# A change to a kernel

A Trainium2 kernel in Tile. Each change is traced through the code before it is run; then its result is given, and at the end why.

## The inputs

From the reference program:

~~~python
D_MODEL = 1024
BATCH = 1
SEQ = 512
DEPTH = 2
N_A_LAYERS = DEPTH // 2
N_B_LAYERS = DEPTH - N_A_LAYERS
EPS = 1e-6
NEG_INF = -1e30
GDN_QK_HEADS = 8
GDN_V_HEADS = 16
GDN_HEAD_DIM = 128
GDN_QK_DIM = GDN_QK_HEADS * GDN_HEAD_DIM
GDN_V_DIM = GDN_V_HEADS * GDN_HEAD_DIM
GDN_CONV_DIM = 2 * GDN_QK_DIM + GDN_V_DIM
GDN_IN_DIM = GDN_CONV_DIM + GDN_V_DIM + 2 * GDN_V_HEADS
GDN_CONV_WIDTH = 4
GDN_CHUNK = 64
SWA_Q_HEADS = 16
SWA_KV_HEADS = 4
SWA_GROUP = SWA_Q_HEADS // SWA_KV_HEADS
SWA_HEAD_DIM = 64
SWA_WINDOW = 128
SWA_BLOCK = 128
REL_BUCKETS = 32
REL_MAX_DISTANCE = 128
D_FF = 2816
FFN_CONV_WIDTH = 3
kernel_name = 'hybrid_gdn_swa_yoco'
_drawn_inputs = setup_inputs
def setup_inputs(seed: int = 0) -> dict:
    key = jax.random.key(seed)
    ks = jax.random.split(key, 24)
    f32 = jnp.float32
    def nrm(k, shape, scale):
        return jax.random.normal(k, shape, f32) * scale
    def gain(k, shape):
        return 1.0 + 0.02 * jax.random.normal(k, shape, f32)
    dt = jnp.exp(jax.random.uniform(ks[5], (N_A_LAYERS, GDN_V_HEADS), f32,
                                    minval=math.log(1e-3), maxval=math.log(1e-1)))
    return {
        'x': nrm(ks[0], (BATCH, SEQ, D_MODEL), 1.0),
        'a_norm_w': gain(ks[1], (N_A_LAYERS, D_MODEL)),
        'a_w_in': nrm(ks[2], (N_A_LAYERS, D_MODEL, GDN_IN_DIM), D_MODEL ** -0.5),
        'a_conv_w': nrm(ks[3], (N_A_LAYERS, GDN_CONV_WIDTH, GDN_CONV_DIM), GDN_CONV_WIDTH ** -0.5),
        'a_a_log': jnp.log(jax.random.uniform(ks[4], (N_A_LAYERS, GDN_V_HEADS), f32,
                                              minval=1.0, maxval=16.0)),
        'a_dt_bias': dt + jnp.log(-jnp.expm1(-dt)),
        'a_out_norm_w': gain(ks[6], (N_A_LAYERS, GDN_HEAD_DIM)),
        'a_w_out': nrm(ks[7], (N_A_LAYERS, GDN_V_DIM, D_MODEL), GDN_V_DIM ** -0.5),
        'kv_norm_w': gain(ks[8], (D_MODEL,)),
        'w_kv': nrm(ks[9], (D_MODEL, 2 * SWA_KV_HEADS * SWA_HEAD_DIM), D_MODEL ** -0.5),
        'b_norm_w': gain(ks[10], (N_B_LAYERS, D_MODEL)),
        'b_w_q': nrm(ks[11], (N_B_LAYERS, D_MODEL, SWA_Q_HEADS * SWA_HEAD_DIM), D_MODEL ** -0.5),
        'b_sinks': nrm(ks[12], (N_B_LAYERS, SWA_Q_HEADS), 0.5),
        'b_w_o': nrm(ks[13], (N_B_LAYERS, SWA_Q_HEADS * SWA_HEAD_DIM, D_MODEL),
                     (SWA_Q_HEADS * SWA_HEAD_DIM) ** -0.5),
        'rel_bias_table': nrm(ks[14], (REL_BUCKETS, SWA_Q_HEADS), 0.5),
        'ffn_norm_w': gain(ks[15], (DEPTH, D_MODEL)),
        'ffn_w_up': nrm(ks[16], (DEPTH, D_MODEL, 2 * D_FF), D_MODEL ** -0.5),
        'ffn_conv_w': nrm(ks[17], (DEPTH, FFN_CONV_WIDTH, 2 * D_FF), FFN_CONV_WIDTH ** -0.5),
        'ffn_conv_b': nrm(ks[18], (DEPTH, 2 * D_FF), 0.02),
        'ffn_w_down': nrm(ks[19], (DEPTH, D_FF, D_MODEL), D_FF ** -0.5),
        'final_norm_w': gain(ks[20], (D_MODEL,)),
    }
def setup_inputs(seed=0):
    import zlib
    import numpy as np
    out = dict(_drawn_inputs(seed))
    spreads = {}
    factors = {'a_out_norm_w': 4.357,
     'kv_norm_w': 8.0,
     'b_norm_w': 8.0,
     'b_sinks': 64.0,
     'ffn_norm_w': 2.879,
     'ffn_conv_b': 3.022,
     'final_norm_w': 8.722}
    for name, (base, spread) in spreads.items():
        noise = np.random.default_rng([zlib.crc32(name.encode()), seed]).standard_normal(out[name].shape)
        drawn = base * np.exp(spread * noise) if base else spread * noise
        out[name] = jnp.asarray(drawn.astype(out[name].dtype))
    for name, factor in factors.items():
        out[name] = (out[name] * factor).astype(out[name].dtype)
    return out
~~~

## The kernel

This version passes the check below. Parts that the changes do not touch are left out, as marked.

~~~python
from contextlib import ExitStack
import concourse.bass as bass
import concourse.tile as tile
from concourse import mybir
from concourse.masks import make_identity
from concourse._compat import with_exitstack
F32 = mybir.dt.float32
F32R = mybir.dt.float32r
BF16 = mybir.dt.bfloat16
AF = mybir.ActivationFunctionType
ALU = mybir.AluOpType
AX = mybir.AxisListType
PSUM = bass.MemoryType.PSUM
DRAM = bass.MemoryType.DRAM
P = 128
T = 512
NC = T // P
D = 1024
KD = D // P
EPS = 1e-6
NEG = -1e30
HQK = 8
HV = 16
DFF = 2816
NF = DFF // P
ORDER = [
# ... lines 27 to 32 left out
SHIFT = {"R": 6, "B": -28, "g": -40, "K": -1, "N": 7, "C": -2, "P": -3}
# ... lines 34 to 60 left out
):
    nc = tc.nc
    V, S, G, PE, SP = nc.vector, nc.scalar, nc.gpsimd, nc.tensor, nc.sync
    cp = ctx.enter_context(tc.tile_pool(name="const", bufs=1))
    dp = ctx.enter_context(tc.tile_pool(name="scratch", bufs=1, space=DRAM))
    cnt = [0]
    def nm(s):
        cnt[0] += 1
        return f"{s}_{cnt[0]}"
    wpool = ctx.enter_context(tc.tile_pool(name="weights", bufs=1, side="right"))
    psum = ctx.enter_context(tc.tile_pool(name="ps", bufs=1, space=PSUM))
    BANKS = {"d": 3, "g": 2, "s": 2, "p": 1}
    main = ctx.enter_context(tc.tile_pool(name="main", bufs=1))
    PAIRS = {"sy": 4, "nt": 2, "kT": 2, "qT": 2, "at": 2, "ktok": 2, "vt": 2, "pz": 2, "m32": 1}
    ROWS = {
# ... lines 76 to 91 left out
    def row(tag, dt=F32, n=T):
        return main.tile([P, n], dt, tag=tag, bufs=ROWS[tag], name=nm(tag))
    def pair(tag, dt=F32):
        return main.tile([P, 2, T], dt, tag=tag, bufs=PAIRS[tag], name=nm(tag))
    def bank(tag):
        return psum.tile([P, T], F32, tag=tag, bufs=BANKS[tag], name=nm(tag))
    def const(shape, dt=F32, s="c"):
        return cp.tile(list(shape), dt, name=nm(s))
    def load_stage(w, r0, kt, c0):
        st = wpool.tile([P, 8, 256], F32, tag="stage", bufs=2, name=nm("stage"))
        SP.dma_start(st[:, :kt, :], tiles_of(w, r0, kt, c0))
        return st
    def tiles_of(w, r0, kt, c0):
        return w[r0 : r0 + kt * P, c0 : c0 + 256].rearrange("(k p) c -> p k c", p=P)
    def cast(st, kt, half, m=P):
        hi = wpool.tile([P, 8, P], F32R, tag="whi", bufs=3, name=nm("whi"))
        lo = wpool.tile([P, 8, P], F32R, tag="wlo", bufs=3, name=nm("wlo"))
        src = st[:, :kt, half * P : half * P + m]
        S.copy(hi[:, :kt, :m], src)
        V.tensor_tensor(lo[:, :kt, :m], src, hi[:, :kt, :m].bitcast(F32), op=ALU.subtract)
        return hi, lo
    def weights():
        return [wpool.tile([P, 8, P], F32R, tag=t, bufs=3, name=nm(t)) for t in ("whi", "wlo")]
    def cast_to(w, at, src):
        n = src.shape[1]
        hi, lo = [t[:, at : at + n, :] for t in w]
        S.copy(hi, src)
        V.tensor_tensor(lo, src, hi.bitcast(F32), op=ALU.subtract)
    def mm3(ps, w, kt, xh, xl, first=True, last=True, m=P):
        hi, lo = w
        for k in range(kt):
            PE.matmul(ps, hi[:, k, :m], xh[k], start=first and k == 0, stop=False)
            PE.matmul(ps, hi[:, k, :m], xl[k][:], start=False, stop=False)
            PE.matmul(ps, lo[:, k, :m], xh[k], start=False, stop=last and k == kt - 1)
    def split(src, hi, lo):
        S.copy(hi[:], src)
        V.tensor_tensor(lo[:], src, hi[:].bitcast(F32), op=ALU.subtract)
    def split_scaled(src, col, hi, lo):
        S.activation(hi[:], src, AF.Identity, scale=col)
        V.scalar_tensor_tensor(lo[:], src, col, hi[:].bitcast(F32), op0=ALU.mult, op1=ALU.subtract)
    xs = []
    for c in range(NC):
        xt = main.tile([P, D], F32, tag="sy", bufs=4, name=nm("xt"))
# ... lines 135 to 137 left out
    first = wpool.tile([P, 8, 256], F32, tag="stage", bufs=2, name=nm("stage"))
    for i in range(2):
        cs = slice(HQK * P + i * P, HQK * P + (i + 1) * P)
        SP.dma_start(first[:, :, i * P : (i + 1) * P], win[:, cs].rearrange("(k p) c -> p k c", p=P))
    held_stage = {HQK * P: first}
    ident = const([P, P], s="ident")
    make_identity(nc, ident[:])
    identr = const([P, P], F32R, s="identr")
    S.copy(identr[:], ident[:])
    ones = const([P, P], s="ones")
    V.memset(ones[:], 1.0)
# ... lines 149 to 153 left out
    def columns(parts, n, s, q=SP):
        st = row("acc", n=P)
        r = 0
        for ap in parts:
            k = ap.shape[0]
            q.dma_start(st[r : r + k, :], ap)
            r += k
        ps = bank("g")
        PE.transpose(ps[:, :n], st[:n, :], ident[:n, :n])
        t = const([P, n], s=s)
        V.tensor_copy(t[:], ps[:, :n])
        return t
# ... lines 166 to 177 left out
    NA, NFFN, NKV, NB, CB = 0, 8, 24, 32, 40
    for c in range(NC):
        junk = main.tile([P, D], F32, tag="nt", bufs=2, name=nm("junk"))
# ... lines 181 to 195 left out
    def conv_silu(ps, t, o):
        acc = row("acc")
        S.activation(acc[:], ps[:], AF.Identity, scale=cw_c[:, 96 + t : 97 + t])
        for d in range(1, 4):
            col = cw_c[:, 32 * (3 - d) + t : 32 * (3 - d) + t + 1]
            V.scalar_tensor_tensor(acc[:, d:], ps[:, : T - d], col, acc[:, d:], op0=ALU.mult, op1=ALU.add)
        S.activation(o, acc[:], AF.Silu)
        return o
    st = [{} for _ in range(4)]
    def project(c0, i):
        if c0 not in held_stage:
            held_stage[c0] = load_stage(win, 0, 8, c0)
        ps = bank("d")
        mm3(ps[:], cast(held_stage[c0], 8, i), KD, xh, xl)
        return ps
    def key_proj(g, i):
        if i == 0:
            st[g]["k"] = pair("kT")
        conv_silu(project(HQK * P + 256 * g, i), 8 + 2 * g + i, st[g]["k"][:, i, :])
    key_proj(0, 0)
    QKV = 2 * HQK * P + HV * P
    gst = wpool.tile([P, 8, 256], F32, tag="stage", bufs=2, name=nm("gst"))
# ... lines 218 to 230 left out
    R = row("sz")
# ... lines 232 to 242 left out
    for c in range(NC):
        cs = slice(c * P, (c + 1) * P)
        V.tensor_tensor_scan(R[32:48, cs], ones[32:48, 0:P], sp_r[32:48, cs], 0.0, op0=ALU.mult, op1=ALU.add)
    for c in range(NC):
        cs = slice(c * P, (c + 1) * P)
        V.tensor_scalar(
            R[64:80, cs], R[32:48, cs], -1.0, R[32:48, c * P + P - 1 : c * P + P], op0=ALU.mult, op1=ALU.add
        )
    gr = row("gr", F32R)[:, :]
    G.memset(gr.bitcast(F32), 0.0)
    S.copy(gr[0:16, :], R[32:48, :])
    ghi2 = row("sz", F32R)
    S.copy(ghi2[32:48, :], R[32:48, :])
    V.tensor_tensor(gr[32:48, :], R[32:48, :], ghi2[32:48, :].bitcast(F32), op=ALU.subtract)
    sk = const([P, 16], s="sk")
    G.memset(sk[:], 0.0)
    G.affine_select(sk[:], sk[:], pattern=[[-1, 16]], compare_op=ALU.not_equal, fill=1.0, base=0, channel_multiplier=1)
    G.affine_select(sk[:], sk[:], pattern=[[-1, 16]], compare_op=ALU.not_equal, fill=1.0, base=-32, channel_multiplier=1)
    skr = const([P, 16], F32R, s="skr")
    S.copy(skr[:], sk[:])
    mneg = row("acc", n=P)
    G.memset(mneg[:], 0.0)
# ... lines 265 to 273 left out
    mnegr = const([P, P], F32R, s="mnegr")
    S.copy(mnegr[:], mneg[:])
    gtp = bank("g")
    for c in range(NC):
        PE.transpose(gtp[:, c * 80 : c * 80 + 80], R[0:80, c * P : (c + 1) * P], ident[0:80, 0:80])
    gt = const([P, NC, 80], s="gt")
    S.copy(gt[:], gtp[:, 0 : NC * 80].rearrange("p (c r) -> p c r", c=NC))
    def hc(ap):
        return ap.rearrange("p c h -> p h c")
# ... lines 283 to 295 left out
    Xg = main.tile([P, 4, T], F32, tag="Xg", bufs=1, name="Xg")
# ... lines 297 to 306 left out
    nd = dp.tile([4, 4, NC, 4, 32, 32], F32, name="nd")
    td = dp.tile([4, 4, NC, 4, 32, 32], F32, name="td")
    od = dp.tile([4, P, NC, T], F32, name="od")
    zd = dp.tile([HV, P, T], F32, name="zd")
    yd = dp.tile([HV, P, T], F32, name="yd")
# ... lines 312 to 323 left out
    def key_norms(g):
        pr = slice(2 * g, 2 * g + 2)
        st[g]["kk"] = pair("m32")
        for i in range(2):
            kT = st[g]["k"][:, i, :]
            ps = bank("g")
            for c in range(NC):
                cs = slice(c * P, (c + 1) * P)
                PE.matmul(ps[:, cs], kT[:, cs], kT[:, cs], start=True, stop=True)
            S.copy(st[g]["kk"][:, i, :], ps[:])
            diag = row("va")
            d3 = diag[:].rearrange("p (c t) -> p c t", c=NC)
# ... lines 336 to 345 left out
        for i in range(2):
            hs = slice(4 * g + 2 * i, 4 * g + 2 * i + 2)
            V.tensor_tensor(
                brk[:, hs, :],
# ... lines 350 to 354 left out
    def key_products(g, i):
        st[g]["nt", i] = pair("nt")
        for j in range(2):
            hh = 2 * i + j
            h = 4 * g + hh
            ps = bank("g")
            PE.matmul(ps[:], skr[:, h : h + 1].to_broadcast([P, P]), gr, start=True, stop=False)
            PE.matmul(
                ps[:].rearrange("p (c t) -> p c t", c=NC),
                identr[:],
                mnegr[:].unsqueeze(1).to_broadcast([P, NC, P]),
                start=False,
                stop=True,
            )
            dt = row("dt")
            for c in range(NC):
                cs = slice(c * P, (c + 1) * P)
                S.activation(dt[:, cs], ps[:, cs], AF.Exp, bias=ngc[:, h, c : c + 1])
            d3 = dt[:].rearrange("p (c t) -> p c t", c=NC)
            V.tensor_tensor(d3, d3, brk[:, h, :].unsqueeze(2).to_broadcast([P, NC, P]), op=ALU.mult)
            nt = st[g]["nt", i][:, j, :]
            V.tensor_tensor(nt, st[g]["kk"][:, i, :], dt[:], op=ALU.mult)
            for b in range(4):
                bs = slice(32 * b, 32 * b + 32)
                SP.dma_start(
                    nd[g, hh, :, b, :, :].rearrange("n s c -> s n c"),
                    nt[bs, :].rearrange("p (n c) -> p n c", n=NC)[:, :, bs],
                )
            st[g]["dt", hh] = dt
    def query_proj(g, i):
        if i == 0:
            st[g]["q"] = pair("qT")
        conv_silu(project(256 * g, i), 2 * g + i, st[g]["q"][:, i, :])
    def query_norms(g):
        for i in range(2):
            ps = bank("g")
            junk = row("va")
            for c in range(NC):
                cs = slice(c * P, (c + 1) * P)
                PE.transpose(ps[:, cs], st[g]["q"][:, i, cs], ident[:])
                S.activation(junk[:, cs], ps[:, cs], AF.Square, accum_out=sse[:, 1, 2 * g + i, c : c + 1])
        pr = slice(2 * g, 2 * g + 2)
        V.tensor_scalar(sse[:, 1, pr, :], sse[:, 1, pr, :], EPS, None, op0=ALU.add)
    def query_products(g, i):
        pq = bank("g")
        for c in range(NC):
            cs = slice(c * P, (c + 1) * P)
            PE.matmul(pq[:, cs], st[g]["k"][:, i, cs], st[g]["q"][:, i, cs], start=True, stop=True)
        at = pair("at")
        for j in range(2):
            V.tensor_tensor(at[:, j, :], pq[:], st[g]["dt", 2 * i + j][:], op=ALU.mult)
            st[g]["at", 2 * i + j] = at[:, j, :]
    def key_tokens(g, i):
        ps = bank("g")
        for c in range(NC):
            cs = slice(c * P, (c + 1) * P)
            PE.transpose(ps[:, cs], st[g]["k"][:, i, cs], ident[:])
        kt = pair("ktok")
        for j in range(2):
            V.tensor_tensor(
                kt[:, j, :].rearrange("p (c t) -> p c t", c=NC),
                ps[:].rearrange("p (c t) -> p c t", c=NC),
                kap[:, 4 * g + 2 * i + j, :].unsqueeze(2).to_broadcast([P, NC, P]),
                op=ALU.mult,
            )
            st[g]["kt", 2 * i + j] = kt[:, j, :]
    def value_proj(g, hh):
        i, j = hh // 2, hh % 2
        v = row("va")
        conv_silu(project(2 * HQK * P + 512 * g + 256 * i, j), 16 + 4 * g + hh, v[:])
        if j == 0:
            st[g]["vt", i] = pair("vt")
        ps = bank("g")
        for c in range(NC):
            cs = slice(c * P, (c + 1) * P)
            PE.transpose(ps[:, cs], v[:, cs], ident[:])
        vt = st[g]["vt", i][:, j, :]
        for c in range(NC):
            cs = slice(c * P, (c + 1) * P)
            S.activation(vt[:, cs], ps[:, cs], AF.Copy, scale=nk[:, 2 * g + i, c : c + 1])
        st[g]["v", hh] = vt
    def solve(g, part):
        if part == 0:
            N = main.tile([64, 32, 32], F32, tag="sy", bufs=4, name=nm("sN"))
            Tm = main.tile([64, 32, 32], F32, tag="sy", bufs=4, name=nm("sT"))
            st[g]["N"], st[g]["T"] = N, Tm
            SP.dma_start(N[:], nd[g].rearrange("h n b s c -> (h n b) s c"))
            tf = Tm[:].rearrange("p a b -> p (a b)")
            G.memset(tf, 0.0)
            G.memset(tf[:, 0:1024:33], 1.0)
        N, Tm = st[g]["N"], st[g]["T"]
        for s in range(8 * part, min(8 * part + 8, 31)):
            n, m = 31 - s, s + 1
            tv = tmp6[0:64, : n * m].rearrange("p (a b) -> p a b", a=n)
            V.tensor_tensor(
                tv,
                N[:, s, s + 1 : 32].unsqueeze(2).to_broadcast([64, n, m]),
                Tm[:, s : s + 1, 0:m].to_broadcast([64, n, m]),
                op=ALU.mult,
            )
            V.tensor_tensor(Tm[:, s + 1 : 32, 0:m], Tm[:, s + 1 : 32, 0:m], tv, op=ALU.subtract)
        if part < 3:
            return
        SP.dma_start(td[g].rearrange("h n b s c -> (h n b) s c"), Tm[:])
        for b in range(4):
            bs = slice(32 * b, 32 * b + 32)
            SP.dma_start(
                Xg[bs, :, :].rearrange("p h (n j) -> p (h n) j", n=NC)[:, :, bs],
                td[g, :, :, b, :, :].rearrange("h n c j -> c (h n) j"),
            )
    def levels(g, pr):
        Yt = pair("sy")
        X = Xg[:, 2 * pr : 2 * pr + 2, :]
        V.transpose(Yt[:].rearrange("p h t -> p (h t)"), X.rearrange("p h t -> p (h t)"))
        y4 = Yt[:].rearrange("p h (n j) -> p (h n) j", n=NC)
        x4 = X.rearrange("p h (n j) -> p (h n) j", n=NC)
        n4 = st[g]["nt", pr][:].rearrange("p h (n j) -> p (h n) j", n=NC)
        z = pz[pr]
        p1, p2 = bank("s"), bank("p")
        for c in range(8):
            PE.matmul(p1[32:64, 32 * c : 32 * c + 32], n4[0:32, c, 32:64], x4[0:32, c, 0:32], start=True, stop=True)
        for c in range(8):
            PE.matmul(
                p2[96:128, 32 * c : 32 * c + 32], n4[64:96, c, 96:128], x4[64:96, c, 64:96], start=True, stop=True
            )
        S.copy(z[32:64, :], p1[32:64, 0:256])
        S.copy(z[96:128, :], p2[96:128, 0:256])
        p3, p4 = bank("s"), bank("p")
        for c in range(8):
            PE.matmul(
                p3[32:64, 32 * c : 32 * c + 32], y4[32:64, c, 32:64], z[32:64, 32 * c : 32 * c + 32], start=True, stop=True
            )
        for c in range(8):
            PE.matmul(
                p3[0:32, 32 * c : 32 * c + 32], z[32:64, 32 * c : 32 * c + 32], y4[32:64, c, 32:64], start=True, stop=True
            )
        for c in range(8):
            PE.matmul(
                p4[64:96, 32 * c : 32 * c + 32], z[96:128, 32 * c : 32 * c + 32], y4[96:128, c, 96:128], start=True, stop=True
            )
        blocks = lambda ps, r: ps[r : r + 32, 0:256].rearrange("p (n j) -> p n j", n=8)
        V.tensor_scalar(x4[32:64, :, 0:32], blocks(p3, 32), -1.0, None, op0=ALU.mult)
        V.tensor_scalar(y4[0:32, :, 32:64], blocks(p3, 0), -1.0, None, op0=ALU.mult)
        V.tensor_scalar(y4[64:96, :, 96:128], blocks(p4, 64), -1.0, None, op0=ALU.mult)
        p6 = bank("p")
        for c in range(8):
            PE.matmul(
                p6[64:128, 64 * c : 64 * c + 64], n4[0:64, c, 64:128], x4[0:64, c, 0:64], start=True, stop=True
            )
        p6s = tmp6
        S.copy(p6s[64:128, :], p6[64:128, :])
        p7 = bank("s")
        for c in range(8):
            PE.matmul(
                p7[0:64, 64 * c : 64 * c + 64],
                p6s[64:128, 64 * c : 64 * c + 64],
                y4[64:128, c, 64:128],
                start=True,
                stop=True,
            )
        yb = y4[0:64, :, 64:128]
        V.tensor_tensor(yb, yb, p7[0:64, :].rearrange("p (n j) -> p n j", n=8), op=ALU.subtract)
        st[g]["y", 2 * pr], st[g]["y", 2 * pr + 1] = Yt[:, 0, :], Yt[:, 1, :]
        G.memset(x4[32:64, :, 0:32], 0.0)
    def scan(g, c):
        w = st[g]
        S0 = w.get("S")
        cs = slice(c * P, (c + 1) * P)
        hj = [(h, slice(h * P, (h + 1) * P)) for h in range(4)]
        if c > 0:
            kS, qS = bank("s"), bank("s")
            for x, t in ((kS, w["k"]), (qS, w["q"])):
                for i in range(2):
                    si = slice(256 * i, 256 * i + 256)
                    PE.matmul(x[:, si], t[:, i, cs], S0[:, si], start=True, stop=True)
            rr, qe = row("rq"), row("rq")
            for h, js in hj:
                V.scalar_tensor_tensor(
                    rr[:, js],
                    kS[:, js],
                    negegc[:, 4 * g + h, c : c + 1],
                    w["v", h][:, cs],
                    op0=ALU.mult,
                    op1=ALU.add,
                )
            for h, js in hj:
                S.activation(qe[:, js], qS[:, js], AF.Copy, scale=egc[:, 4 * g + h, c : c + 1])
        pu = bank("s")
        for h, js in hj:
            PE.matmul(
                pu[:, js], w["y", h][:, cs], rr[:, js] if c > 0 else w["v", h][:, cs], start=True, stop=True
            )
        us = row("us")
        S.copy(us[:], pu[:])
        if c < NC - 1:
            pS = bank("p")
            for h, js in hj:
                PE.matmul(pS[:, js], w["kt", h][:, cs], us[:, js], start=True, stop=True)
            sn = row("S")
            if c == 0:
                V.tensor_copy(sn[:], pS[:])
            else:
                for h, js in hj:
                    V.scalar_tensor_tensor(
                        sn[:, js],
                        S0[:, js],
                        egl[:, 4 * g + h, c : c + 1],
                        pS[:, js],
                        op0=ALU.mult,
                        op1=ALU.add,
                    )
            w["S"] = sn
        po = bank("s")
        for h, js in hj:
            PE.matmul(po[:, js], w["at", h][:, cs], us[:, js], start=True, stop=True)
        ot = row("o")
        if c > 0:
            V.tensor_tensor(ot[:], qe[:], po[:], op=ALU.add)
        else:
            V.tensor_copy(ot[:], po[:])
        junk = qe if c > 0 else row("rq")
        for h, js in hj:
            S.activation(junk[:, js], ot[:, js], AF.Square, accum_out=sso[:, 4 * g + h, c : c + 1])
        SP.dma_start(od[g, :, c, :], ot[:])
    def out_norms(g):
        hs = slice(4 * g, 4 * g + 4)
        fs = f_c[:, hs, :].rearrange("p (i j) c -> p i j c", i=2)
        V.tensor_scalar(f_c[:, hs, :], sso[:, hs, :], 1.0 / P, None, op0=ALU.mult)
        for j in range(2):
            V.scalar_tensor_tensor(
                fs[:, :, j, :],
                sse[:, 1, 2 * g : 2 * g + 2, :],
                P * EPS,
                fs[:, :, j, :],
                op0=ALU.mult,
                op1=ALU.add,
            )
        S.activation(f_c[:, hs, :], f_c[:, hs, :], AF.Sqrt)
        V.reciprocal(f_c[:, hs, :], f_c[:, hs, :])
    def gate_proj(h):
        ps = project(QKV + 256 * (h // 2), h % 2)
        sz = row("sz")
        S.activation(sz[:], ps[:], AF.Silu)
        SP.dma_start(zd[h], sz[:])
    def gate(h):
# ... lines 600 to 604 left out
        for c in range(NC):
            cs = slice(c * P, (c + 1) * P)
            S.activation(ot[:, cs], ot[:, cs], AF.Copy, scale=f_c[:, h, c : c + 1])
        pt = bank("g")
# ... lines 609 to 612 left out
    rb = dp.tile([16, 384], F32, name="rb")
    sink = const([P, 16], s="sink")
    nsink = const([P, 16], s="nsink")
    def bias_rows():
        SP.dma_start(sink[:], b_sinks[0:1, :].to_broadcast([P, 16]))
        V.tensor_scalar(nsink[:], sink[:], -1.0, None, op0=ALU.mult)
        oh_t = row("gr")
        SP.dma_start(oh_t[0:32, 0:P], onehot)
        SP.dma_start(oh_t[0:32, P : P + 16], rel_bias_table)
        rp = bank("g")
        PE.matmul(rp[0:16, 0:P], oh_t[0:32, P : P + 16], oh_t[0:32, 0:P], start=True, stop=True)
        rv = row("zl")
        V.memset(rv[0:16, 0:384], NEG)
        V.tensor_copy(rv[0:16, P - 1 : 2 * P - 1], rp[0:16, 0:P])
        SP.dma_start(rb[:], rv[0:16, 0:384])
    JOBS = {
# ... lines 629 to 643 left out
    pos = 0
    for i, line in enumerate(ORDER):
        for word in line.split():
            a, n = word[0], [int(d) for d in word[1:]]
# ... lines 648 to 658 left out
    ROLES = {
# ... lines 660 to 667 left out
        "rstd": ["p6s"],
        "qh": ["rq"],
        "ql": ["S"],
        "Ta": ["o"],
        "Tb": ["rq"],
    }
    YROLE = ["kT", "qT", "nt", "nt", "sy", "sy", "kT", "qT", "sy", "sy", "at", "at", "ktok", "ktok", "vt", "vt"]
    turn = {}
    def nxt(role, tags):
        turn[role] = turn.get(role, -1) + 1
        return tags[turn[role] % len(tags)]
    def r2(role, dt=F32):
        return row(nxt(role, ROLES[role]), dt)
    def wide(role):
        return pair(nxt("wide", YROLE), F32R)
    yh, yl = [], []
    for h2 in range(HV // 2):
        a, b = wide("G"), wide("L")
        for j in range(2):
            yr = r2("u")
# ... lines 688 to 691 left out
    h4 = main.tile([P, 4, T], F32, tag="Xg", bufs=1, name="h4")
# ... lines 693 to 695 left out
    for m in range(KD):
# ... lines 697 to 700 left out
        for c in range(NC):
            PE.transpose(pt[:, c * P : (c + 1) * P], x3[:, c, :], ident[:])
        S.copy(hT[m], pt[:])
    for m2 in range(KD // 2):
        sts = [load_stage(a_w_out[0], 1024 * u, 8, 256 * m2) for u in range(2)]
# ... lines 706 to 712 left out
    def rstd_cols(h):
# ... lines 714 to 722 left out
        for c in range(NC):
            PE.matmul(ps[:, c : c + 1], acc[:, c * P : (c + 1) * P], onec, start=True, stop=True)
        rt = const([P, NC], s="rt")
        S.activation(rt[:], ps[:, 0:NC], AF.Sqrt, bias=epsc[:, 0:1], scale=1.0 / D)
        V.reciprocal(rt[:], rt[:])
        return rt
    def third_stage():
        return main.tile([P, 6, 256], F32, tag="st3", bufs=1, name=nm("st3"))
    def rstd_rows(h):
        rt = rstd_cols(h)
        dg = third_stage()[:, 0:2, :].rearrange("p k c -> p (k c)")
        V.tensor_tensor(
            dg[:].rearrange("p (c t) -> p c t", c=NC),
            ident[:].unsqueeze(1).to_broadcast([P, NC, P]),
            rt[:].unsqueeze(2).to_broadcast([P, NC, P]),
            op=ALU.mult,
        )
        ps = bank("g")
        PE.matmul(ps[:], ones[:], dg[:], start=True, stop=True)
        r = r2("rstd")
        S.copy(r[:], ps[:])
        return r
    def normed(h, off):
        xh, xl = [], []
        for k in range(KD):
            a, b = r2("xh", F32R), r2("xl", F32R)
            split_scaled(h[k], norm_c[:, off + k : off + k + 1], a, b)
            xh.append(a)
            xl.append(b)
        return xh, xl
    def ffn(l, h, last=False):
        wup, wdn = ffn_w_up[l], ffn_w_down[l]
        uh, ul = normed(h, NFFN + 8 * l)
        rs = rstd_rows(h)
        def tap(j, t):
            i = j * 2 * NF + t
            return fcw[l][:, i : i + 1] if i < 128 else onw_c[:, 4 * l + i - 128 : 4 * l + i - 127]
# ... lines 760 to 772 left out
        for t0, t1 in ((0, 12), (12, NF)):
# ... lines 774 to 792 left out
            for m2 in range(KD // 2):
                srcs = [tiles_of(wdn, (t0 + 2 * r[0]) * P, 2 * len(r), 256 * m2) for r in parts]
                sts = [down_stage(src) for src in srcs]
                if not (plain and m2 == KD // 2 - 1):
                    todo.append(seven_products(sts, srcs, parts, sevens, h_pairs[m2], m2 % 2))
# ... lines 798 to 805 left out
                def last_mm(ps, ws, ts, u):
                    r = parts[u]
                    for i, k in enumerate(range(2 * r[0], 2 * r[-1] + 2)):
                        (hi, lo), (xhi, xlo) = ws[u], xs2[k]
                        PE.matmul(ps, hi[:, i, :], xhi[:, ts], start=k == 0, stop=False)
                        PE.matmul(ps, hi[:, i, :], xlo[:, ts], start=False, stop=False)
                        PE.matmul(ps, lo[:, i, :], xhi[:, ts], start=False, stop=k == 2 * n - 1)
                ws = [cast(sts[u], 2 * len(parts[u]), 0) for u in range(2)]
                ps = bank("d")
                for u in range(2):
                    last_mm(ps[:], ws, slice(0, T), u)
                V.tensor_tensor(h[KD - 2], h[KD - 2], ps[:], op=ALU.add)
                ws = [cast(sts[u], 2 * len(parts[u]), 1) for u in range(2)]
                final(h, lambda ps, ts, u: last_mm(ps, ws, ts, u))
    HALF = [slice(0, 256), slice(256, 512)]
    def form_rows():
        for _ in range(len(YROLE)):
            w = wide("G")
            yield w[:, 0, :]
            yield w[:, 1, :]
        for tag in ("S", "S", "us", "f", "f", "f", "gr"):
            yield row(tag, F32R)[:]
        w = pair("m32", F32R)
        yield w[:, 0, :]
        yield w[:, 1, :]
        yield row("acc", F32R)[:]
    def forms(f0, f1, rows, plain):
        B11, B12, B21, B22 = f0[:, HALF[0]], f0[:, HALF[1]], f1[:, HALF[0]], f1[:, HALF[1]]
        ta, tb = r2("Ta"), r2("Tb")
        V.tensor_tensor(ta[:, HALF[0]], B12, B11, op=ALU.subtract)
        V.tensor_tensor(ta[:, HALF[1]], B22, ta[:, HALF[0]], op=ALU.subtract)
        V.tensor_tensor(tb[:, HALF[0]], B22, B12, op=ALU.subtract)
        V.tensor_tensor(tb[:, HALF[1]], B21, ta[:, HALF[1]], op=ALU.subtract)
        def parts(src, hi, lo):
            S.copy(hi, src)
            V.tensor_tensor(lo, src, hi.bitcast(F32), op=ALU.subtract)
            return hi, lo
        def halves(names, w):
            return {n: [t[:, HALF[i]] for t in w] for i, n in enumerate(names)}
        w1 = parts(f1[:], next(rows), next(rows))
        out = {"f1": w1, **halves(("B21", "B22"), w1)}
# ... lines 847 to 856 left out
    def down_stage(src):
        kt = src.shape[1]
        turns[0] += 1
        if turns[0] % 3 == 0:
            st = third_stage()
        else:
            st = wpool.tile([P, 8, 256], F32, tag="stage", bufs=2, name=nm("stage"))
        SP.dma_start(st[:, :kt, :], src)
        return st
    def seven_products(sts, srcs, parts, sevens, hp, odd):
        h11, h12, h21, h22 = [hp[:, i, HALF[u]] for i in range(2) for u in range(2)]
        n = len(sevens)
        def blocks(u):
            e, o = slice(0, 2 * len(parts[u]), 2), slice(1, 2 * len(parts[u]), 2)
            return sts[u][:, e, 0:P], sts[u][:, o, 0:P], sts[u][:, e, P : 2 * P], sts[u][:, o, P : 2 * P]
        def product(ps, w, at, form, u, first=True, step=2):
            for i, k in enumerate(parts[u]):
                hi, lo = sevens[k][form]
                wk = at + step * i
                kw = dict(skip_group_check=not first)
                PE.matmul(ps, w[0][:, wk, :], hi, start=first and k == 0, stop=False, **kw)
                PE.matmul(ps, w[0][:, wk, :], lo, start=False, stop=False, **kw)
                PE.matmul(ps, w[1][:, wk, :], hi, start=False, stop=k == n - 1, **kw)
        def add(dst, ps):
            V.tensor_tensor(dst, dst, ps, op=ALU.add)
        a, b, d, c = [bank(t)[:, 0:256] for t in ("d", "g", "s", "d" if odd else "p")]
        for u in range(2):
            A11, A12, A21, A22 = blocks(u)
            nk, end = len(parts[u]), u == 1
            V.tensor_tensor(A21, A21, A22, op=ALU.add)
            w = cast(sts[u], 2 * nk, 0)
            product(a, w, 0, "B11", u)
            if end:
                add(h11, a)
            product(b, w, 1, "B21", u)
            if end:
                add(h11, b)
            V.tensor_tensor(A11, A21, A11, op=ALU.subtract)
            V.tensor_tensor(A12, A12, A11, op=ALU.subtract)
            w = cast(sts[u], 2 * nk, 1)
            product(d, w, 0, "T1", u)
            if end:
                add(h22, d)
            product(c, w, 1, "T4", u)
            if end:
                add(h21, c)
            V.tensor_tensor(A22, A22, A11, op=ALU.subtract)
            yield
        e = bank("p" if odd else "g")[:, 0:256]
        w4 = weights()
        for u in range(2):
            w = cast(sts[u], 2 * len(parts[u]), 0)
            product(a, w, 0, "T2", u, first=False)
            product(d, w, 1, "B22", u, first=False)
            cast_to(w4, 4 * u, blocks(u)[3])
        add(hp.rearrange("p u (v t) -> p (u v) t", v=2)[:, 1:4, :], a.unsqueeze(1).to_broadcast([P, 3, 256]))
        add(h12, d)
        for u in range(2):
            product(e, w4, 4 * u, "T3", u, step=1)
        add(hp[:, 1, :].rearrange("p (u t) -> p u t", u=2), e.unsqueeze(1).to_broadcast([P, 2, 256]))
        yield
    def final(h, last_down):
        hw, acc = [], None
        for k in range(KD):
            t = r2("xh")
            hw.append(t)
            if k == KD - 1:
                break
            V.tensor_scalar(t[:], h[k], onw_c[:, 9 + k : 10 + k], None, op0=ALU.mult)
            sq = r2("sum" if acc is None else "hsq")
            S.activation(sq[:], h[k], AF.Square)
            if acc is None:
                acc = sq
            else:
                V.tensor_tensor(acc[:], acc[:], sq[:], op=ALU.add)
        def turned(hf, c, tag):
            pt = bank(tag)
            for k in range(4):
                PE.transpose(pt[:, k * P : (k + 1) * P], hw[4 * hf + k][:, c * P : (c + 1) * P], ident[:])
            return pt
        halves = [bank("d") for _ in range(2)]
        S.activation(warm[:], acc[:, 0:1], AF.Sqrt)
        front = [turned(0, c, t) for c, t in enumerate(["s", "s", "p", "g"])]
        h7, w7 = h[KD - 1], hw[KD - 1]
        sq7 = r2("hsq")
        rt = const([P, NC], s="rt")
        ts = [slice(0, 256), slice(256, 512)]
        def finish(u):
            cs = slice(2 * u, 2 * u + 2)
            S.activation(sq7[:, ts[u]], h7[:, ts[u]], AF.Square)
            V.tensor_scalar(w7[:, ts[u]], h7[:, ts[u]], onw_c[:, 16:17], None, op0=ALU.mult)
            V.tensor_tensor(acc[:, ts[u]], acc[:, ts[u]], sq7[:, ts[u]], op=ALU.add)
            back = [turned(1, 2 * u, "d"), turned(1, 2 * u + 1, "s" if u else "d")]
            ps = bank("g")
            for c in (2 * u, 2 * u + 1):
                PE.matmul(ps[:, c : c + 1], acc[:, c * P : (c + 1) * P], onec, start=True, stop=True)
            S.activation(rt[:, cs], ps[:, cs], AF.Sqrt, bias=epsc[:, 0:1], scale=1.0 / D)
            V.reciprocal(rt[:, cs], rt[:, cs])
            for c in (2 * u, 2 * u + 1):
                for hf, pt in enumerate((front[c], back[c % 2])):
                    y = r2("xl")
                    if hf:
                        S.activation(y[:], pt[:], AF.Copy, scale=rt[:, c : c + 1])
                    else:
                        V.tensor_scalar(y[:], pt[:], rt[:, c : c + 1], None, op0=ALU.mult)
                    SP.dma_start(out[0, c * P : (c + 1) * P, hf * T : (hf + 1) * T], y[:])
        def add(u):
            V.tensor_tensor(h7[:, ts[u]], h7[:, ts[u]], halves[u][:, 0:256], op=ALU.add)
        last_down(halves[0][:, 0:256], ts[0], 0)
        last_down(halves[0][:, 0:256], ts[0], 1)
        add(0)
        last_down(halves[1][:, 0:256], ts[1], 0)
        finish(0)
        last_down(halves[1][:, 0:256], ts[1], 1)
        add(1)
        finish(1)
    Vp = main.tile([P, NC, 256], F32, tag="m32", bufs=1, name="Vp")
    def attention(h):
        toep = rb[:]
        kbh = [wide("G") for g in range(4)]
        kbl = [wide("L") for g in range(4)]
        for a, b in zip(kbh, kbl):
            for t in (a, b):
                G.memset(t[0:64, 1, :].bitcast(F32), 0.0)
                G.memset(t[64:128, 0, :].bitcast(F32), 0.0)
        kxh, kxl = normed(h, NKV)
        rs = rstd_rows(h)
        for kv in range(2):
            st = load_stage(w_kv, 0, 8, 256 * kv)
            for i in range(2):
                ps = bank("d")
                mm3(ps[:], cast(st, 8, i), KD, kxh, kxl)
                f = r2("va")
                V.tensor_tensor(f[:], ps[:], rs[:], op=ALU.mult)
                if kv == 0:
                    for j in range(2):
                        g = 2 * i + j
                        src = f[64 * j : 64 * j + 64, :]
                        near, far = (slice(0, 64), slice(64, 128)) if j == 0 else (slice(64, 128), slice(0, 64))
                        hn_, hf_ = kbh[g][near, j, :], kbh[g][far, 1 - j, :]
                        S.copy(hn_, src)
                        S.copy(hf_, src)
                        V.tensor_tensor(kbl[g][near, j, :], src, hn_.bitcast(F32), op=ALU.subtract)
                        V.tensor_tensor(kbl[g][far, 1 - j, :], src, hn_.bitcast(F32), op=ALU.subtract)
                else:
                    pt = bank("g")
                    for c in range(NC):
                        PE.transpose(pt[:, c * P : (c + 1) * P], f[:, c * P : (c + 1) * P], ident[:])
                    S.copy(Vp[:, :, i * P : (i + 1) * P], pt[:].rearrange("p (c e) -> p c e", c=NC))
        qxh, qxl = normed(h, NB)
        stq = {}
        def query(p):
            if p % 2 == 0:
                stq[p // 2] = load_stage(b_w_q[0], 0, 8, 128 * p)
            bt = r2("u")
            b3 = bt[:].rearrange("p (j k) -> p j k", j=2)
            shifted = bass.AP(toep.tensor, toep.offset + 2 * p * 384, [[1, P], [384, 2], [1, 256]])
            SP.dma_start(b3, shifted)
            ps = bank("d")
            mm3(ps[:], cast(stq[p // 2], 8, p % 2), KD, qxh, qxl)
            qf = r2("va")
            V.scalar_tensor_tensor(qf[:], ps[:], 0.125, rs[:], op0=ALU.mult, op1=ALU.mult)
            qh, ql = r2("qh", F32R), r2("ql", F32R)
            split(qf[:], qh, ql)
            return qh, ql, b3
        def attend(p, qh, ql, b3):
            g = p // 2
            po = bank("p")
            for n in range(NC):
                ns = slice(n * P, (n + 1) * P)
                k0 = max(n - 1, 0) * P
                W = (n + 1) * P - k0
                sc = bank("s")
                s3 = sc[:, 0 : 2 * W].rearrange("p (j k) -> p j k", j=2)
                PE.matmul(s3, qh[:, ns], kbh[g][:, :, k0 : k0 + W], start=True, stop=False)
                PE.matmul(s3, qh[:, ns], kbl[g][:, :, k0 : k0 + W], start=False, stop=False)
                PE.matmul(s3, ql[:, ns], kbh[g][:, :, k0 : k0 + W], start=False, stop=True)
                e = r2("ga")
                e3 = e[:, 0 : 2 * W].rearrange("p (j k) -> p j k", j=2)
                V.tensor_tensor(e3, s3, b3[:, :, W - 1 :: -1], op=ALU.add)
                sm = cp.tile([P, 8], F32, tag="sm", bufs=6, name=nm("sm"))
                mx, ngm, den, es = sm[:, 0:2], sm[:, 2:4], sm[:, 4:6], sm[:, 6:8]
                V.tensor_reduce(mx, e3, axis=AX.X, op=ALU.max)
                V.scalar_tensor_tensor(ngm, mx, -1.0, nsink[:, 2 * p : 2 * p + 2], op0=ALU.mult, op1=ALU.min)
                V.tensor_tensor(es, sink[:, 2 * p : 2 * p + 2], ngm, op=ALU.add)
                S.activation(es, es, AF.Exp)
                for j in range(2):
                    S.activation(e3[:, j, :], e3[:, j, :], AF.Exp, bias=ngm[:, j : j + 1], accum_out=den[:, j : j + 1])
                V.tensor_tensor(den, den, es, op=ALU.add)
                V.reciprocal(den, den)
                for j in range(2):
                    if j == 1:
                        S.activation(e3[:, j, :], e3[:, j, :], AF.Copy, scale=den[:, j : j + 1])
                    else:
                        V.tensor_scalar(e3[:, j, :], e3[:, j, :], den[:, j : j + 1], None, op0=ALU.mult)
                pt = bank("g")
                nt = 2 * W // P
                for b in range(nt):
                    bs = slice(b * P, (b + 1) * P)
                    PE.transpose(pt[:, bs], e[:, bs], ident[:])
                pT = r2("pT")
                S.copy(pT[:, 0 : 2 * W], pt[:, 0 : 2 * W])
                for b in range(nt):
                    j, kb = b // (nt // 2), b % (nt // 2)
                    PE.matmul(
                        po[64 * j : 64 * j + 64, ns],
                        Vp[:, k0 // P + kb, 64 * g : 64 * g + 64],
                        pT[:, b * P : (b + 1) * P],
                        start=kb == 0,
                        stop=kb == nt // 2 - 1,
                    )
            if p % 2 == 0:
                at[:] = [wide("G"), wide("L")]
            a, b = at[0][:, p % 2, :], at[1][:, p % 2, :]
            split(po[:], a, b)
            return a, b
        ah, al, at = [], [], []
        qs = [query(0), query(1)]
        for p in range(8):
            a, b = attend(p, *qs[p])
            ah.append(a)
            al.append(b)
            if p + 2 < 8:
                qs.append(query(p + 2))
        for m2 in range(KD // 2):
            st = load_stage(b_w_o[0], 0, 8, 256 * m2)
            for j in range(2):
                m = 2 * m2 + j
                ps = bank("d")
                mm3(ps[:], cast(st, 8, j), KD, ah, al)
                V.tensor_tensor(h[m], h[m], ps[:], op=ALU.add)
    ffn(0, hT)
    attention(hT)
    ffn(1, hT, last=True)
_INS = [
    "x",
    "a_norm_w",
    "a_w_in",
    "a_conv_w",
    "a_a_log",
    "a_dt_bias",
    "a_out_norm_w",
    "a_w_out",
    "kv_norm_w",
    "w_kv",
    "b_norm_w",
    "b_w_q",
    "b_sinks",
    "b_w_o",
    "rel_bias_table",
    "ffn_norm_w",
    "ffn_w_up",
    "ffn_conv_w",
    "ffn_conv_b",
    "ffn_w_down",
    "final_norm_w",
]
_OUTS = [((1, T, D), "float32")]
_STARTS = list(range(16)) + [16, 19, 21, 24, 27, 31, 35, 40, 46, 52, 59, 67, 77, 87, 99, 113, 128]
def kernel(**inputs):
    import numpy as _np
    import concourse.bacc as _bacc
    import concourse.tile as _tile
    from concourse import mybir as _mybir
    from concourse.bass_utils import run_bass_kernel_spmd as _run
    nc = _bacc.Bacc("TRN2", target_bir_lowering=False, num_devices=1, dynamic_dma_scratch_size=1024)
    onehot = _np.zeros((32, P), _np.float32)
    for b in range(32):
        for d in range(_STARTS[b], _STARTS[b + 1]):
            onehot[b, d] = 1.0
    arrays, args = {}, []
    for name in _INS + ["onehot"]:
        a = onehot if name == "onehot" else _np.ascontiguousarray(inputs[name])
        arrays[f"in_{name}_dram"] = a
        args.append(nc.dram_tensor(f"in_{name}_dram", a.shape, _mybir.dt.from_np(a.dtype), kind="ExternalInput").ap())
    for i, (shape, dtype) in enumerate(_OUTS):
        dt = _mybir.dt.from_np(_np.dtype(dtype))
        args.append(nc.dram_tensor(f"out_{i}_dram", shape, dt, kind="ExternalOutput").ap())
    with _tile.TileContext(nc) as tc:
        kernel_body(tc, *args)
    r = _run(nc, [arrays], core_ids=[0])
    return r.results[0]["out_0_dram"]
~~~

## The check

Each version is built for the chip and then run in the instruction-level simulator with its race detector on. The run must end, and the outputs must be finite and agree with the reference within bounds. A version can fail by a data race, a semaphore race, a deadlock, NaN or inf, wrong values, a read of memory that it has not written, or a refusal by the build. The simulator fills memory that was never written with NaN and refuses most reads of bytes that still belong to an earlier tile. Tile gives a tile its slot at its first write; tiles of one tag take their slots in the order in which the code first writes them, while other ready work may be reordered; a deadlock over slots is found when the kernel is built.

## Change 1, to the kernel above

~~~diff
--- before.py
+++ after.py
@@ -973,12 +973,7 @@
     Vp = main.tile([P, NC, 256], F32, tag="m32", bufs=1, name="Vp")
     def attention(h):
         toep = rb[:]
-        kbh = [wide("G") for g in range(4)]
-        kbl = [wide("L") for g in range(4)]
-        for a, b in zip(kbh, kbl):
-            for t in (a, b):
-                G.memset(t[0:64, 1, :].bitcast(F32), 0.0)
-                G.memset(t[64:128, 0, :].bitcast(F32), 0.0)
+        kbh, kbl = [[w[:, i, :] for w in [wide(r) for _ in range(2)] for i in range(2)] for r in "GL"]
         kxh, kxl = normed(h, NKV)
         rs = rstd_rows(h)
         for kv in range(2):
@@ -993,11 +988,10 @@
                         g = 2 * i + j
                         src = f[64 * j : 64 * j + 64, :]
                         near, far = (slice(0, 64), slice(64, 128)) if j == 0 else (slice(64, 128), slice(0, 64))
-                        hn_, hf_ = kbh[g][near, j, :], kbh[g][far, 1 - j, :]
-                        S.copy(hn_, src)
-                        S.copy(hf_, src)
-                        V.tensor_tensor(kbl[g][near, j, :], src, hn_.bitcast(F32), op=ALU.subtract)
-                        V.tensor_tensor(kbl[g][far, 1 - j, :], src, hn_.bitcast(F32), op=ALU.subtract)
+                        S.copy(kbh[g][near, :], src)
+                        S.copy(kbh[g][far, :], src)
+                        for half in (near, far):
+                            V.tensor_tensor(kbl[g][half, :], src, kbh[g][near, :].bitcast(F32), op=ALU.subtract)
                 else:
                     pt = bank("g")
                     for c in range(NC):
@@ -1028,9 +1022,10 @@
                 W = (n + 1) * P - k0
                 sc = bank("s")
                 s3 = sc[:, 0 : 2 * W].rearrange("p (j k) -> p j k", j=2)
-                PE.matmul(s3, qh[:, ns], kbh[g][:, :, k0 : k0 + W], start=True, stop=False)
-                PE.matmul(s3, qh[:, ns], kbl[g][:, :, k0 : k0 + W], start=False, stop=False)
-                PE.matmul(s3, ql[:, ns], kbh[g][:, :, k0 : k0 + W], start=False, stop=True)
+                for i, (a, b) in enumerate(((qh, kbh), (qh, kbl), (ql, kbh))):
+                    for j in range(2):
+                        js = slice(64 * j, 64 * j + 64)
+                        PE.matmul(s3[:, j, :], a[js, ns], b[g][js, k0 : k0 + W], start=i == 0, stop=i == 2)
                 e = r2("ga")
                 e3 = e[:, 0 : 2 * W].rearrange("p (j k) -> p j k", j=2)
                 V.tensor_tensor(e3, s3, b3[:, :, W - 1 :: -1], op=ALU.add)
~~~

### Trace

**Step 1. The diff, hunk by hunk.**
- Hunk 1 replaces eight `wide` pairs and sixteen `G.memset` calls by one comprehension. It touches the pair tags of `YROLE`, the `"wide"` turn counter, and the shape of each `kbh[g]`/`kbl[g]`, now `[P, T]` instead of `[P, 2, T]`.
- Hunk 2 drops the index `j`/`1 - j` from the K copies. Both partition halves of one row of 512 columns are now filled, by two `S.copy` and two `V.tensor_tensor`.
- Hunk 3 replaces three 128-row matmuls by six 64-row matmuls. They write the two halves of `s3`, which lies in one bank of tag `"s"`.

**Step 2. Names and indices of hunk 1.** In `[[w[:, i, :] for w in [wide(r) for _ in range(2)] for i in range(2)] for r in "GL"]` the outer loop has two trips, so the unpacking into `kbh, kbl` fits. Each trip makes two pairs and four views. Entry g is half g % 2 of pair g // 2, so `kbh[0]` to `kbh[3]` are distinct bytes.

**Step 3. Does the shifted rotation cause a slot deadlock?** `wide` takes its turn with `nxt("wide", YROLE)`, whatever the role name. Attention drew 8 + 8 = 16 tags and now draws 4 + 8 = 12. The turn at entry depends on the omitted ffn code; taking position 0, the K tiles get kT, qT, nt, nt. The `at` pairs then get sy, sy at p=0, kT, qT at p=2, sy, sy at p=4 and at, at at p=6. No tag exceeds its count: kT 2 of 2, qT 2 of 2, nt 2 of 2, sy 4 of 4, at 2 of 2. Any other start draws 12 consecutive entries of a 16-entry cycle, in which each tag occurs exactly as often as it has slots, so attention cannot need more slots than exist. The later `form_rows` still draws one whole cycle; the attention tiles it displaces are last read in `mm3(ps[:], cast(st, 8, j), KD, ah, al)` or earlier. On the printed lines no cycle appears; the middle of ffn and `forms` is partly left out.

**Step 4. Who writes the bytes that the matmuls read, now that the memsets are gone?** For `kv == 0`, i=0, j=0: g=0, near is 0:64, far is 64:128. `S.copy(kbh[g][near, :], src)` and `S.copy(kbh[g][far, :], src)` fill all 128 partitions by 512 columns. For i=1, j=1: g=3, near is 64:128, far is 0:64, again both. The `for half in (near, far)` loop fills `kbl[g]` the same way. The zeros served only the 128-row contraction; rows `js` alone are now contracted. Nothing unwritten is read.

**Step 5. Operand legality in hunk 2.** Both SBUF inputs of the subtraction, `src` and `kbh[g][near, :]`, start at partition 64j. The Vector hazard of inputs in different quadrants therefore does not arise. Only the output's start differs for `far`.

**Step 6. The mathematics of hunk 3.** For n=0, k0=0 and W=128, so `s3` has two blocks of 128 columns. For n=1 to 3, W=256, the blocks are columns 0:256 and 256:512 and the whole 2 KiB bank is used. Head j's query lies in partitions 64j:64j+64, and `a[js, ns]` meets `b[g][js, ...]`. Shapes are [64,128] against [64,W], giving [128,W]: the intended products, if each sum accumulates alone.

**Step 7. Does each sum accumulate alone?** The issue order for one n is (i=0, j=0), (0,1), (1,0), (1,1), (2,0), (2,1), with `start=i == 0`. The Trainium skill, on PSUM, states that a matmul with the first flag clears the written-bits of the whole 2 KiB bank over the quadrants it writes, not just of its columns. All six matmuls write all four quadrants.
- (0,0) clears the bank, writes columns 0:W and sets their bits.
- (0,1) clears the bank again, including the bits of 0:W, then writes W:2W and sets those.
- (1,0), without the flag, finds the bits of 0:W clear and overwrites: `qh*kbh` of head 0 is lost.
- (1,1), (2,0) and (2,1) add.

Head j=0 ends with `qh*kbl + ql*kbh`, only the small correction terms. This holds for every n and p, on any schedule that keeps issue order. On a chip this fault alone would give finite and wrong values in the even heads. Heads with j=1 come out right.

**Step 8. Is issue order enough between j=0 and j=1?** Contracting rows 0:64 selects the upper row groups of the array, rows 64:128 the lower. The Trainium skill's TensorE page describes matmuls on distinct row groups running concurrently, with starts a few ns apart. Its PSUM page states that different row tiles may not access one PSUM bank at once, and that two TensorE writes from different row tiles of one tiling mode into one bank and quadrant raise the collision error.

Both writes go to the tile `sc = bank("s")`: one bank, all four quadrants, adjacent columns. Disjoint columns do not help, since the conflict goes by bank and quadrant. Which line could order them? Between (0,0) and (0,1) there is no reader and no other engine. Both are TensorE instructions, and Tile leaves such a pair with queue order only, which does not suffice across row tiles. No semaphore stands between them, nor between (0,1) and (1,0).

**Step 9. Contrast with other row-tiled places.** In `levels`, `p1` is fed by rows 0:32 and `p2` by rows 64:96, from separate tiles `bank("s"), bank("p")`. Both matmul sets into `p3` contract rows 32:64, and `p4` has rows 96:128 alone. In `attend`, `po` is split by output partitions but contracts all 128 rows. So hunk 3 is the only printed place with two row tiles in one PSUM tile, and it closes by nothing.

**Step 10. Remaining places.** The bias add reads `s3` after all six matmuls, as a cross-engine dependency that Tile waits on. `e`, `sm` and `pT` are untouched. Growth in space is negative. Whether the builder objects to a second open group in a bank cannot be told from the lines.

**Step 11. Weighing.** Two faults stand, both in hunk 3. The unordered writes of two row tiles into one bank are met at the first pair of score matmuls, p=0, n=0, while the kernel runs with the race detector on. The lost partial sum of head 0 is equally certain. The forecast is a data race in the form of a PSUM bank conflict, with wrong values behind it.

Verdict before the run: it fails with a data race (chance of passing: 3 in 100).

### Result

The version failed with a data race.

~~~text
PsumBankConflict: PSUM bank conflict (core 0): PE WRITE(s_1407_8708) and the earlier PE WRITE(s_1407_8708) both use PSUM bank 3, partitions 0-31, and nothing orders them: the earlier instruction is PE instruction #4737 and engine PE is only synchronized with PE instructions through #4712. PSUM collision: two Tensor Engine matmuls from different row tiles (stationary operands at SBUF partitions 0 and 64, tiling mode 64x128) write the same PSUM bank quadrant (partitions 0-127 and 0-127) without ordering. The PE array runs different row tiles of one tiling mode concurrently; on trn2 this is NRT error 1004 (PSUM_COLLISION) at 4 or more fp32 columns per matmul and silently wrong sums at 1-2 columns.
Prior Instruction I-8709 :  PE Matmult wait:S[Activation_49]>=874 out=[dt.float32@s_1407_8708_set:[[512, 128], [1, 128]]] in=[dt.float32r@kT_1322_8370_set:[[1024, 64], [1, 128]], dt.float32r@rq_1397_8666_set:[[512, 64], [1, 128]]] start_tensor_calc=True stop_tensor_calc=False tile_size=(64, 128) tile_position=(0, 0) 
Current Instruction I-8710 :  PE Matmult out=[dt.float32@s_1407_8708_set+128:[[512, 128], [1, 128]]] in=[dt.float32r@kT_1322_8370_set+65536:[[1024, 64], [1, 128]], dt.float32r@rq_1397_8666_set+32768:[[512, 64], [1, 128]]] start_tensor_calc=True stop_tensor_calc=False tile_size=(64, 128) tile_position=(64, 0) 
~~~

## Trying a fix

Steps 7 and 8 found both faults. `PE WRITE(s_1407_8708)` is `sc`; I-8709 and I-8710, stationary operands at partitions 0 and 64, share PSUM bank 3 unordered. A bank per head gives each row tile its own bank and also saves head 0's partial sum from the second `start`.

~~~diff
--- before.py
+++ after.py
@@ -1021,13 +1021,13 @@
                 k0 = max(n - 1, 0) * P
                 W = (n + 1) * P - k0
-                sc = bank("s")
-                s3 = sc[:, 0 : 2 * W].rearrange("p (j k) -> p j k", j=2)
+                sc = [bank("s") for _ in range(2)]
                 for i, (a, b) in enumerate(((qh, kbh), (qh, kbl), (ql, kbh))):
                     for j in range(2):
                         js = slice(64 * j, 64 * j + 64)
-                        PE.matmul(s3[:, j, :], a[js, ns], b[g][js, k0 : k0 + W], start=i == 0, stop=i == 2)
+                        PE.matmul(sc[j][:, 0:W], a[js, ns], b[g][js, k0 : k0 + W], start=i == 0, stop=i == 2)
                 e = r2("ga")
                 e3 = e[:, 0 : 2 * W].rearrange("p (j k) -> p j k", j=2)
-                V.tensor_tensor(e3, s3, b3[:, :, W - 1 :: -1], op=ALU.add)
+                for j in range(2):
+                    V.tensor_tensor(e3[:, j, :], sc[j][:, 0:W], b3[:, j, W - 1 :: -1], op=ALU.add)
                 sm = cp.tile([P, 8], F32, tag="sm", bufs=6, name=nm("sm"))
                 mx, ngm, den, es = sm[:, 0:2], sm[:, 2:4], sm[:, 4:6], sm[:, 6:8]
~~~

Each bank now holds one group of three matmuls from one row tile, so neither collision nor lost sum remains. Both `s` slots are taken per block and freed by the two bias adds, which need no further `s` bank; the total stays at eight. Reuse waits for those adds. The shifted `wide` rotation meets partly omitted ffn code, hidden until now: a small risk. Indexing the reversed bias by `j` is another. Chance of passing: 90 in 100.

The patched version passed the check.

The run confirms that a bank per head ends the conflict and that the values agree; it was not run on a chip. The patch cures both faults and keeps the six half-height matmuls. One block now takes both `s` slots, and the bias add becomes two. The forecast's "hidden until now" does not hold for a slot deadlock: the failing version had already been built.

## Why change 1 failed

The deciding rule is in the message and on the Trainium skill's PSUM page: different row tiles of one tiling mode may not write one bank and quadrant at once, whatever the columns. Before the change one 128-row contraction against zeroed off-head halves made a single row tile, and one `start=True` matmul covered both heads' columns.

A chip would be harmed too: the skill page measured error 1004 at four or more fp32 columns per matmul, and these write 128 or 256.

The trace in hindsight. The forecast was right, and step 8 decided it; the result confirms its pair (0,0) and (0,1).

Step 7's second fault follows from the PSUM page, but no run showed it alone, since the simulator stopped first. The patched version lacks it, because each bank holds one group with one start flag.

Step 3 took a starting turn that depends on left-out lines, and said so. The failing version was already built without a slot deadlock, and the patched version, with the same rotation, passed.

Step 10's "Growth in space is negative" holds only for the pairs that attention draws, four fewer than before. The reserved space stays the same, since the tags and their slot counts are unchanged.

To carry over. When a contraction is split into matmuls whose operands start at different SBUF partitions, so that they run on different row tiles, check that no two of these row tiles write one PSUM bank and quadrant, or that more than the TensorE queue orders them. If they share a bank and quadrant, also check that a later start flag does not clear the written-bits of a sum that is still open.
